# A change to a kernel

A Trainium2 kernel in Tile. Each change is traced through the code before it is run; then its result is given, and at the end why.

## The inputs

From the reference program:

~~~python
D_MODEL = 1024
BATCH = 1
SEQ = 256
DEPTH = 2
N_EVEN = (DEPTH + 1) // 2
N_ODD = DEPTH // 2
D_FF = 2816
RMS_EPS = 1e-6
MIX_WIDTH = D_MODEL
GMLP_WIDTH = MIX_WIDTH // 2
GMLP_GROUPS = 4
GMLP_GROUP_DIM = GMLP_WIDTH // GMLP_GROUPS
GMLP_CHUNK = 128
MOBA_WIDTH = MIX_WIDTH - GMLP_WIDTH
MOBA_HEAD_DIM = 128
MOBA_HEADS = MOBA_WIDTH // MOBA_HEAD_DIM
MOBA_BLOCK = 256
MOBA_TOPK = 3
MOBA_Q_CHUNK = 64
ROPE_THETA = 500000.0
ROT_DIM = MOBA_HEAD_DIM // 4
HYB_IN_WIDTH = 2 * GMLP_WIDTH + 3 * MOBA_WIDTH
CONV_WIDTH = 3
CONV_DIM = D_MODEL
NEG_INF = -1e30
kernel_name = 'hybrid_gmlp_moba_shortconv_macaron'
_drawn_inputs = setup_inputs
def setup_inputs(seed: int = 0) -> dict:
    key = jax.random.key(seed)
    ks = jax.random.split(key, 16)
    def nrm(k, shape, fan_in):
        return jax.random.normal(k, shape, jnp.float32) * (fan_in ** -0.5)
    def gain(k, shape):
        return 1.0 + 0.02 * jax.random.normal(k, shape, jnp.float32)
    return {
        'x': jax.random.normal(ks[0], (BATCH, SEQ, D_MODEL), jnp.float32),
        'positions': jnp.broadcast_to(jnp.arange(SEQ, dtype=jnp.int32)[None, :], (BATCH, SEQ)),
        'ffn_norm': gain(ks[1], (DEPTH, 2, D_MODEL)),
        'ffn_w_gate': nrm(ks[2], (DEPTH, 2, D_MODEL, D_FF), D_MODEL),
        'ffn_w_up': nrm(ks[3], (DEPTH, 2, D_MODEL, D_FF), D_MODEL),
        'ffn_w_down': nrm(ks[4], (DEPTH, 2, D_FF, D_MODEL), D_FF),
        'mix_norm': gain(ks[5], (DEPTH, D_MODEL)),
        'hyb_w_in': nrm(ks[6], (N_EVEN, D_MODEL, HYB_IN_WIDTH), D_MODEL),
        'gmlp_v_norm': gain(ks[7], (N_EVEN, GMLP_WIDTH)),
        'gmlp_w_s': nrm(ks[8], (N_EVEN, GMLP_GROUPS, GMLP_CHUNK, GMLP_CHUNK), GMLP_CHUNK),
        'gmlp_b_s': 1.0 + 0.1 * jax.random.normal(ks[9], (N_EVEN, GMLP_GROUPS, GMLP_CHUNK), jnp.float32),
        'hyb_w_out': nrm(ks[10], (N_EVEN, MIX_WIDTH, D_MODEL), MIX_WIDTH),
        'conv_w_in': nrm(ks[11], (N_ODD, D_MODEL, 3 * CONV_DIM), D_MODEL),
        'conv_w': nrm(ks[12], (N_ODD, CONV_WIDTH, CONV_DIM), CONV_WIDTH),
        'conv_w_out': nrm(ks[13], (N_ODD, CONV_DIM, D_MODEL), CONV_DIM),
        'final_norm': gain(ks[14], (D_MODEL,)),
    }
def setup_inputs(seed=0):
    import zlib
    import numpy as np
    out = dict(_drawn_inputs(seed))
    spreads = {}
    factors = {'ffn_norm': 2.903, 'gmlp_v_norm': 24.603, 'final_norm': 8.257, 'gmlp_b_s': 3.157}
    for name, (base, spread) in spreads.items():
        noise = np.random.default_rng([zlib.crc32(name.encode()), seed]).standard_normal(out[name].shape)
        drawn = base * np.exp(spread * noise) if base else spread * noise
        out[name] = jnp.asarray(drawn.astype(out[name].dtype))
    for name, factor in factors.items():
        out[name] = (out[name] * factor).astype(out[name].dtype)
    return out
~~~

## The kernel

This version passes the check below. Parts that the changes do not touch are left out, as marked.

~~~python
import math
from contextlib import ExitStack
import numpy as np
import concourse.bass as bass
import concourse.tile as tile
from concourse import mybir
from concourse._compat import with_exitstack
F32 = mybir.dt.float32
FR = mybir.dt.float32r
I32 = mybir.dt.int32
AF = mybir.ActivationFunctionType
ALU = mybir.AluOpType
AX = mybir.AxisListType
PSUM = bass.MemoryType.PSUM
P = 128
S = 256
NT = S // P
D = 1024
KB = D // P
FF = 2816
FB = FF // P
EPS = 1e-6
H = 4
HD = 128
HALF = 16
NEG = -1e30
RAW_BUFS = 5
HI_BUFS = 4
LO_BUFS = 4
AHEAD = 3
ORDER = "nnsnsnsnssnsnsnsnsnssnsssn"
class Item:
    def __init__(self, loads, split, sums=(), drop=None):
        self.loads, self.sums, self.split = loads, sums, split
        self.drop = [split] if drop is None else drop
class Weights:
    def __init__(self, nc, pool, items):
        self.nc, self.pool, self.items = nc, pool, items
        self.src = [load for item in items for load in item.loads]
        self.loaded = self.summed = self.highs = self.lows = self.used = 0
        self.raw, self.parts, self.queue = {}, {}, []
        self.free = [f"raw{i}" for i in range(RAW_BUFS)]
    def load_piece(self, i, s, e):
        name, src = self.src[i]
        if name not in self.raw:
            tag = self.free.pop(0)
            self.raw[name] = self.pool.tile(list(src.shape), F32, tag=tag, bufs=1, name="raw"), tag
            self.loaded = i + 1
        self.nc.sync.dma_start(self.raw[name][0][:, s:e], src[:, s:e])
    def load(self):
        while self.loaded < len(self.src) and self.free:
            self.load_piece(self.loaded, 0, self.src[self.loaded][1].shape[1])
    def tile(self, i):
        return self.raw[self.items[i].split][0]
    def part(self, i, tag):
        parts = self.parts.setdefault(i, {})
        if tag not in parts:
            parts[tag] = self.pool.tile(list(self.tile(i).shape), FR, tag=tag,
                                        bufs=HI_BUFS if tag == "whi" else LO_BUFS, name=f"{tag}{i}")
        return parts[tag]
    def sums(self, n):
        while self.summed < min(len(self.items), n):
            for dst, x, y, op in self.items[self.summed].sums:
                self.nc.vector.tensor_tensor(self.raw[dst][0], self.raw[x][0], self.raw[y][0], op=op)
            self.summed += 1
    def high(self, i, s, e):
        self.nc.scalar.activation(self.part(i, "whi")[:, s:e], self.tile(i)[:, s:e], AF.Copy)
        self.highs = i + 1
    def low(self, i, s, e):
        hi, lo, raw = self.part(i, "whi"), self.part(i, "wlo"), self.tile(i)
        self.nc.vector.tensor_tensor(lo[:, s:e], raw[:, s:e], hi[:, s:e].bitcast(F32), op=ALU.subtract)
        self.lows = i + 1
        if e == raw.shape[1]:
            for name in self.items[i].drop:
                self.free.append(self.raw.pop(name)[1])
            self.load()
    def afterwards(self, fn):
        self.queue.append(fn)
    def catch_up(self):
        n = min(len(self.items), self.used + AHEAD)
        while self.highs < n:
            self.sums(self.highs + 1)
            self.high(self.highs, 0, self.tile(self.highs).shape[1])
        self.flush(min(len(self.items), self.used + AHEAD - 1))
        self.sums(self.used + AHEAD + 1)
    def flush(self, n=None):
        while self.lows < (self.highs if n is None else n):
            self.low(self.lows, 0, self.tile(self.lows).shape[1])
        queue, self.queue = self.queue, []
        for fn in queue:
            fn()
    def next(self, later=False):
        i = self.used
        self.used += 1
        if not later:
            self.catch_up()
        parts = self.parts.pop(i)
        return parts["whi"], parts["wlo"]
@with_exitstack
def block_kernel(ctx: ExitStack, tc: tile.TileContext, a, out):
    nc = tc.nc
    const = ctx.enter_context(tc.tile_pool(name="const", bufs=1))
    wpool = ctx.enter_context(tc.tile_pool(name="w", bufs=1))
    act = ctx.enter_context(tc.tile_pool(name="act", bufs=1))
    psum = ctx.enter_context(tc.tile_pool(name="psum", bufs=1, space=PSUM))
    ctx.enter_context(tc.manual_schedule())
    turns = {"ps": 0, "m": 0}
    def ps(i=None):
        if i is None:
            i = turns["ps"] = (turns["ps"] + 1) % 3
        return psum.tile([P, 2, 512], F32, tag=f"ps{i}", bufs=1, name="ps")
    def misc(i=None):
        if i is None:
            i = turns["m"] = (turns["m"] + 1) % 2
        return psum.tile([P, 512], F32, tag=f"m{i}", bufs=1, name="misc")
    def cols(w):
        return w.rearrange("(kb p) c -> p kb c", p=P)
    names = iter(range(1 << 20))
    def chunk(src):
        name = next(names)
        return Item([(name, src)], name)
    def plain_unit(g, u, c):
        for k in range(0, KB, 4):
            for w in (g, u):
                yield chunk(w[:, k:k + 4, c])
    def sum_unit(g, u, c):
        b11, b12, b21, b22 = (next(names) for _ in range(4))
        lo, hi = slice(0, 4), slice(4, 8)
        yield Item([(b11, u[:, lo, c])], b11, drop=[])
        yield Item([(b12, g[:, lo, c])], b11, [(b11, b11, b12, ALU.subtract)], drop=[])
        yield Item([(b22, g[:, hi, c])], b11, [(b11, b11, b22, ALU.subtract)], drop=[])
        yield Item([], b22, drop=[])
        yield Item([], b12, [(b12, b12, b22, ALU.add)], drop=[b12, b22])
        yield Item([(b21, u[:, hi, c])], b21, drop=[])
        yield Item([], b11, [(b11, b11, b21, ALU.add)], drop=[b11, b21])
    def unit_cols(j):
        return slice(256 + j * 512, 256 + (j + 1) * 512)
    def ffn_items(l, s, natural):
        g, u, d = (cols(a[n][l, s]) for n in ("ffn_w_gate", "ffn_w_up", "ffn_w_down"))
        yield chunk(g[:, :, :256])
        yield chunk(u[:, :, :256])
        plain = (i for j in (0, 2, 4) for i in plain_unit(g, u, unit_cols(j)))
        sums = (i for j in (1, 3) for i in sum_unit(g, u, unit_cols(j)))
        for c in ORDER:
            yield next(plain if c == "n" else sums)
        if natural:
            for c in range(2):
                for f in range(0, FB, 4):
                    yield chunk(d[:, f:min(f + 4, FB), c * 512:(c + 1) * 512])
        else:
            for dp in range(KB // 2):
                for f in range(0, FB, 8):
                    yield chunk(d[:, f:min(f + 8, FB), dp * 256:(dp + 1) * 256])
    def all_items():
        yield from ffn_items(0, 0, False)
        w = cols(a["hyb_w_in"][0])
        u = 0
        for c in (2, 3, 1, None, 4, None):
            if c is None:
                yield chunk(w[:, :, u * 256:(u + 1) * 256])
                u += 1
            else:
                for k in range(0, KB, 4):
                    yield chunk(w[:, k:k + 4, c * 512:(c + 1) * 512])
        w = cols(a["hyb_w_out"][0])
        for c in range(4):
# ... lines 167 to 177 left out
    W = Weights(nc, wpool, list(all_items()))
    ident = const.tile([P, P], F32, name="ident")
# ... lines 180 to 182 left out
    ones = const.tile([P, P], F32, name="ones")
    nc.vector.memset(ones, 1.0)
    causal = const.tile([P, NT * P], F32, name="causal")
# ... lines 186 to 188 left out
    warm = const.tile([P, 1], F32, name="warm")
    gains = {}
    def gain_rows(dma, sources):
        rows = act.tile([P, P], F32, tag="rows", bufs=2, name="rows")
        nc.vector.memset(rows, 0.0)
        r0 = 0
        for _, v in sources:
            dma.dma_start(rows[r0:r0 + v.shape[0]], v)
            r0 += v.shape[0]
        def columns():
            m = misc(1)
            nc.tensor.transpose(m[:, :P], rows, ident)
            g = const.tile([P, r0], F32, name=f"gains_{sources[0][0]}")
            nc.vector.tensor_copy(g, m[:, :r0])
            c = 0
            for name, v in sources:
                gains[name] = g[:, c:c + v.shape[0]]
                c += v.shape[0]
        return columns
    def gain(name, i):
        return gains[name][:, i:i + 1]
    def mm_t(dst, w, x, start, stop):
        whi, wlo = w
        nc.tensor.matmul(dst, whi, x, start=start, stop=False, skip_group_check=True)
        nc.tensor.matmul(dst[:, :S], wlo, x[:, :S], start=False, stop=stop, skip_group_check=True)
    def mm_run(dst, ws, xs, start, stop):
        n = len(xs)
        for k in range(0, n, 2):
            for i in (k, k + 1):
                nc.tensor.matmul(dst, ws[i][0], xs[i], start=start and i == 0, stop=False, skip_group_check=True)
            for i in (k, k + 1):
                nc.tensor.matmul(dst[:, :S], ws[i][1], xs[i][:, :S], start=False, stop=stop and i == n - 1,
                                 skip_group_check=True)
    def mm_s(dst, w, x, start, stop):
        whi, wlo = w
        nc.tensor.matmul(dst[:, :S], whi, x[:, :S], start=start, stop=False, skip_group_check=True)
        nc.tensor.matmul(dst[:, :S], whi, x[:, S:], start=False, stop=False, skip_group_check=True)
        nc.tensor.matmul(dst[:, :S], wlo, x[:, :S], start=False, stop=stop, skip_group_check=True)
    def mm_n(dst, x, w, start, stop):
        (whi, wlo), (xhi, xlo) = w, x
        nc.tensor.matmul(dst, xhi, whi, start=start, stop=False, skip_group_check=True)
        nc.tensor.matmul(dst, xhi, wlo, start=False, stop=False, skip_group_check=True)
        nc.tensor.matmul(dst, xlo, whi, start=False, stop=stop, skip_group_check=True)
    def rsqrt(dst, src, scale, bias=EPS):
        n = src.shape[-1]
        def tmp(name, dtype=F32):
            return act.tile([P, n], dtype, tag=f"rs_{name}{n}", bufs=1, name=f"rs_{name}")
        v, h, q, z = tmp("v"), tmp("h", I32), tmp("q"), tmp("z")
        nc.vector.tensor_scalar(v, src, scale, bias, op0=ALU.mult, op1=ALU.add)
# ... lines 238 to 248 left out
    def rsqrt_root(dst, src, scale, bias):
        v, q, y = (act.tile([P, 1], F32, tag=f"rr_{name}", bufs=1, name=f"rr_{name}") for name in "vqy")
        nc.scalar.activation(y, src, AF.Sqrt, scale=scale, bias=bias)
        nc.vector.tensor_scalar(v, src, scale, bias, op0=ALU.mult, op1=ALU.add)
        nc.vector.reciprocal(y, y)
        nc.vector.scalar_tensor_tensor(q, y, -0.5, y, op0=ALU.mult, op1=ALU.mult)
        nc.vector.tensor_tensor(q, q, v, op=ALU.mult)
        nc.vector.scalar_tensor_tensor(dst, q, 1.5, y, op0=ALU.add, op1=ALU.mult)
    def half(t, b):
        return t[:, b * S:(b + 1) * S]
    xT = [const.tile([P, 2 * S], F32, name=f"xT{c}") for c in range(KB // 2)]
    class Norm:
        def __init__(self, gain_of):
            self.gain_of = gain_of
            self.x = [None] * KB
            self.acc = act.tile([P, 2 * S], F32, tag="acc", bufs=1, name="acc")
            self.sums = self.rstd = self.rbc = None
        def parts(self, c, src):
            for b in range(2):
                d = 2 * c + b
                self.x[d] = act.tile([P, 2 * S], FR, tag=f"x{d}", name=f"x{d}")
                nc.scalar.activation(half(self.x[d], 0), half(src, b), AF.Copy, scale=self.gain_of(d))
            for b in range(2):
                d = 2 * c + b
                hi, lo = half(self.x[d], 0), half(self.x[d], 1)
                nc.vector.scalar_tensor_tensor(lo, half(src, b), self.gain_of(d), hi.bitcast(F32),
                                               op0=ALU.mult, op1=ALU.subtract)
        def squares(self, c):
            if c == 0:
                nc.scalar.activation(self.acc, xT[c], AF.Square)
            else:
                sq = act.tile([P, 2 * S], F32, tag="sq", bufs=2, name="sq")
                nc.scalar.activation(sq, xT[c], AF.Square)
                nc.vector.tensor_tensor(self.acc, self.acc, sq, op=ALU.add)
            if c == KB // 2 - 1:
                self.sums = act.tile([P, S], F32, tag="sums", bufs=1, name="sums")
                nc.vector.tensor_tensor(self.sums, half(self.acc, 0), half(self.acc, 1), op=ALU.add)
        def column(self):
            m = misc()
            for t in range(NT):
                nc.tensor.matmul(m[:, t:t + 1], self.sums[:, t * P:(t + 1) * P], ones[:, :1], start=True, stop=True)
            self.rstd = act.tile([P, NT], F32, tag="rstd", bufs=1, name="rstd")
            rsqrt(self.rstd, m[:, :NT], 1.0 / D)
            self.diag = act.tile([P, NT, P], F32, tag="sums", bufs=1, name="diag")
            for t in range(NT):
                nc.vector.tensor_scalar(self.diag[:, t], ident, self.rstd[:, t:t + 1], None, op0=ALU.mult)
        def broadcast(self):
            m = misc()
            nc.tensor.matmul(m[:, :S], ones, self.diag.rearrange("p t i -> p (t i)"), start=True, stop=True)
            self.rbc = act.tile([P, 1, S], F32, tag="rbc", bufs=1, name="rbc")
            nc.scalar.activation(self.rbc[:, 0], m[:, :S], AF.Copy)
            self.rbc2 = self.rbc.to_broadcast([P, 2, S])
    def residual(norm, y, scale):
        for c in y:
            for b in range(2):
                nc.vector.scalar_tensor_tensor(pair(xT[c]), y[c][:, :, b * S:(b + 1) * S], scale, pair(xT[c]),
                                               op0=ALU.mult, op1=ALU.add)
        for c in y:
            norm.parts(c, xT[c])
    def pair(t):
        return t.rearrange("p (b s) -> p b s", b=2)
    def big(name, dtype=F32):
        return act.tile([P, 2, 512], dtype, tag="h", bufs=11, name=name)
    def split(src, j, late=False):
        x = big(f"hx{j}", FR)
        hi, lo = x[:, :, :S], x[:, :, S:]
        nc.scalar.activation(hi, pair(src), AF.Copy)
        def low():
            nc.vector.tensor_tensor(lo, pair(src), hi.bitcast(F32), op=ALU.subtract)
        if late:
            W.afterwards(low)
        else:
            low()
        return [x[:, b] for b in range(2)]
    def copied(p, tag):
        r = act.tile([P, 2 * S], F32, tag=tag, bufs=2, name=tag)
        nc.scalar.activation(pair(r), p, AF.Copy)
        return r
    def added(p, tag):
        r = copied(p[:, :, S:], tag)
        nc.vector.tensor_tensor(pair(r), pair(r), p[:, :, :S], op=ALU.add)
        return r
    def by_token(x, row, tag):
        r = x if len(x.shape) == 2 else act.tile([P, 2 * S], F32, tag=tag, bufs=2, name=tag)
        nc.vector.tensor_tensor(pair(r), pair(x) if len(x.shape) == 2 else x, row.to_broadcast([P, 2, S]),
                                op=ALU.mult)
        return r
    def wcol(w, k, c):
        return w[0][:, k, c * P:(c + 1) * P], w[1][:, k, c * P:(c + 1) * P]
    def t_step(tiles, k, x, start, stop, mm=mm_t):
        for w, p in tiles:
            for b in range(2):
                mm(p[:, b], wcol(w, k, b), x, start, stop)
    def open_pairs(xs, order=range(KB), mm=mm_t):
        tiles = [(W.next(later=i > 0), ps()) for i in range(2)]
        W.flush(W.used + 1)
        order = list(order)
        for k in order:
            t_step(tiles, k, xs[k], k == order[0], k == order[-1], mm)
        return [p for _, p in tiles]
    def t_pair(xs, mid=None, mm=None, p=None):
        w, p = W.next(), p or ps()
        for b in range(2):
            if b and mid is not None:
                mid()
            if mm is None:
                mm_run(p[:, b], [wcol(w, k, b) for k in range(len(xs))], xs, True, True)
                continue
            for k in range(len(xs)):
                mm(p[:, b], wcol(w, k, b), xs[k], k == 0, k == len(xs) - 1)
        return p
    def out_projection(h, norm, order):
        ys = open_pairs(h, order)
        W.catch_up()
        residual(norm, dict(enumerate(ys)), 1.0)
        done = range(2)
        for c in range(2, KB // 2):
            y = t_pair(h)
            for d in done:
                norm.squares(d)
            residual(norm, {c: y}, 1.0)
            done = [c]
        norm.squares(c)
    class Sums:
        def __init__(self, norm):
            self.norm, self.parts = norm, []
        def gained(self):
            self.xg = [big(f"xg{k}").rearrange("p a (b s) -> p (a b) s", b=2) for k in range(2)]
            for d in range(KB):
                nc.scalar.activation(self.xg[d // 4][:, d % 4], half(xT[d // 2], d % 2), AF.Copy,
                                     scale=self.norm.gain_of(d))
            self.tmp = [big(f"xs{i}") for i in range(2)]
        def x(self, t, k):
            return self.xg[k][:, :, t * P:(t + 1) * P]
        def make(self, i):
            f = [self.tmp[j // 2][:, j % 2].rearrange("p (b i) -> p b i", b=4) for j in range(4)]
            if i == 0:
                nc.vector.tensor_tensor(f[0], self.x(1, 1), self.x(1, 0), op=ALU.subtract)
            elif i == 1:
                nc.vector.scalar_tensor_tensor(f[1], f[0], -1.0, self.x(0, 0), op0=ALU.mult, op1=ALU.subtract)
            elif i == 2:
                nc.vector.tensor_tensor(f[2], self.x(0, 1), f[1], op=ALU.add)
            else:
                nc.vector.tensor_tensor(f[3], self.x(1, 0), self.x(0, 0), op=ALU.subtract)
            r = big(f"xp{i}", FR)
            src = self.tmp[i // 2][:, i % 2]
            nc.scalar.activation(r[:, 0], src, AF.Copy)
            nc.vector.tensor_tensor(r[:, 1], src, r[:, 0].bitcast(F32), op=ALU.subtract)
            self.parts.append([[r[:, j, k * P:(k + 1) * P] for j in range(2)] for k in range(4)])
    room = {}
    def ffn(norm, nxt, hooks=None, opened=None, squares=None):
        h = [None] * FB
        later = []
        def run_later():
            fn = later.pop(0) if later else None
            if fn is not None:
                fn()
        def gated(g, u):
            s, v = (by_token(x, norm.rbc, tag) for x, tag in ((g, "ev_g"), (u, "ev_u")))
            nc.scalar.activation(s, s, AF.Silu)
            nc.vector.tensor_tensor(v, s, v, op=ALU.mult)
            h[:2] = split(v, 0, True)
        def turned(v, f, n):
            def turn(q):
                m = misc(1)
                for b in range(2):
                    for t in range(NT):
                        o = (2 * q + b) * P
                        nc.tensor.transpose(m[:, b * S + t * P:b * S + (t + 1) * P], v[t][:, o:o + P], ident)
                h[f + 2 * q:f + 2 * q + 2] = split(m, f + 2 * q)
            later.extend([None] * n + [lambda: turn(0)] + [None] * (2 - n) + [lambda: turn(1)])
        def x_at(t, d):
            return tuple(half(norm.x[d], j)[:, t * P:(t + 1) * P] for j in range(2))
        def times(u, t, dst, src):
            nc.vector.scalar_tensor_tensor(dst, u, norm.rstd[:, t:t + 1], src, op0=ALU.mult, op1=ALU.mult)
        def silu(dst, g, t):
            nc.scalar.activation(dst, g, AF.Silu, scale=norm.rstd[:, t:t + 1])
        def plain(f):
            p, s = [None, None], []
            for i in range(2):
                for j in range(2):
                    w = W.next()
                    if i == 0:
                        p[j] = ps((last + 2 * j) % 3)
                    for kk in range(4):
                        for t in range(NT):
                            mm_n(p[j][:, t], x_at(t, 4 * i + kk), (w[0][:, kk], w[1][:, kk]), i + kk == 0, i + kk == 4)
                    if i and j == 0:
                        for t in range(NT):
                            s.append(act.tile([P, 512], F32, tag="ev_g", bufs=2, name="s"))
                            silu(s[t], p[0][:, t], t)
                    if i and j == 1:
                        v = [act.tile([P, 512], F32, tag="ev_u", bufs=2, name="v") for t in range(NT)]
                        for t in range(NT):
                            times(p[1][:, t], t, v[t], s[t])
                        turned(v, f, 1)
                    yield
        def summed(f):
            p, b = ps((last + 1) % 3), misc(0)
            a, c = p[:, 0], p[:, 1]
            if "sums" not in room:
                room["sums"] = act.tile([P, 4, 512], F32, tag="xn", bufs=1, name="r")
            p1, s0, s1 = (room["sums"][:, i] for i in range(3))
            def product(dst, x, first, last):
                w = W.next()
                for kk in range(4):
                    mm_n(dst, x(kk), (w[0][:, kk], w[1][:, kk]), first and kk == 0, last and kk == 3)
            def add(dst, x, y):
                nc.vector.tensor_tensor(dst, x, y, op=ALU.add)
            product(a, lambda k: x_at(0, k), True, True)
            nc.scalar.activation(p1, a, AF.Copy)
            yield
            product(c, lambda k: xs.parts[0][k], True, True)
            add(s1, p1, c)
            yield
            product(b, lambda k: xs.parts[1][k], True, True)
            add(s0, p1, b)
            yield
            product(c, lambda k: xs.parts[2][k], False, True)
            add(s0, s0, c)
            silu(s0, s0, 0)
            yield
            product(b, lambda k: xs.parts[3][k], False, True)
            add(s1, s1, b)
            silu(s1, s1, 1)
            yield
            product(a, lambda k: x_at(0, 4 + k), False, True)
            times(a, 0, s0, s0)
            yield
            product(b, lambda k: x_at(1, 4 + k), False, True)
            add(p1, p1, b)
            times(p1, 1, s1, s1)
            turned([s0, s1], f, 2)
            yield
        last = turns["ps"]
        xs = Sums(norm)
        pairs = opened or open_pairs(norm.x)
        if not opened:
            xs.gained()
            xs.make(0)
            xs.make(1)
        g0, u0 = (added(p, tag) for p, tag in zip(pairs, ("ev_g", "ev_u")))
        W.catch_up()
        turns["ps"] = (last + 2) % 3
        steps = {"n": (i for j in (0, 2, 4) for i in plain(2 + 4 * j)),
                 "s": (i for j in (1, 3) for i in summed(2 + 4 * j))}
        def first():
            gated(g0, u0)
        if opened:
            head = {0: [squares, xs.gained], 1: [norm.column, lambda: xs.make(0)], 2: [norm.broadcast, first],
                    3: [lambda: xs.make(1)]}
        else:
            head = {0: [norm.column], 1: [norm.broadcast], 2: [first]}
        head[5], head[6] = [lambda: xs.make(2)], [lambda: xs.make(3)]
        for i, kind in enumerate(ORDER):
            next(steps[kind])
            run_later()
            for fn in head.get(i, ()):
                fn()
            if hooks and i in hooks:
                hooks[i]()
        later[:] = [fn for fn in later if fn is not None]
        if nxt is None:
            return h, run_later
        for c in range(KB // 2):
            y = ps()
            for f0 in range(0, FB, 8):
                w = W.next()
                for b in range(2):
                    run_later()
                    n = min(8, FB - f0)
                    mm_run(y[:, b], [wcol(w, i, b) for i in range(n)], h[f0:f0 + n], f0 == 0, f0 + n == FB)
            residual(nxt, {c: y}, 0.5)
            nxt.squares(c)
        return None
    small = {}
    def load_small():
        small["turn"] = gain_rows(nc.sync, [
            ("mix", a["mix_norm"].rearrange("l (b p) -> (l b) p", p=P)),
            ("vn", a["gmlp_v_norm"].rearrange("l (b p) -> (l b) p", p=P)),
            ("cw", a["conv_w"].rearrange("l i (b p) -> (l i b) p", p=P))])
        pos = small["pos"] = const.tile([P, NT], I32, name="pos_i")
        nc.sync.dma_start(pos, a["positions"][0].rearrange("(t p) -> p t", p=P))
        invf = small["invf"] = const.tile([P, HALF], F32, name="invf")
        nc.sync.dma_start(invf, bass.AP(tensor=a["inv_freq"].tensor, offset=a["inv_freq"].offset,
                                        ap=[[0, P], [1, HALF]]))
        w_s = small["w"] = act.tile([P, H, P], F32, tag="sq", bufs=2, name="w_s")
        nc.sync.dma_start(w_s, a["gmlp_w_s"][0].rearrange("g t s -> t g s"))
        b_bc = small["b"] = act.tile([P, H, P], F32, tag="z", bufs=2, name="b_bc")
# ... lines 538 to 541 left out
    def v3(x):
        return x.rearrange("p (t i) -> p t i", t=NT)
    def angles():
        n = NT * HALF
        def tmp(name):
            return const.tile([P, n], F32, name=name)
        posf = const.tile([P, NT, 1], F32, name="posf")
# ... lines 549 to 570 left out
    def sines():
        ang, ng = small["ang"]
        sn, cs = (const.tile([P, NT * HALF], F32, name=name) for name in ("sin1", "cos1"))
        nc.scalar.activation(sn, ang, AF.Sin)
        nc.scalar.activation(cs, ng, AF.Sin)
        small["sc"] = sn, cs
    def tables():
        sn, cs = small["sc"]
        cc = const.tile([P, NT, 1, 2, HALF], F32, name="cos2")
        ss = const.tile([P, NT, 1, 2, HALF], F32, name="sin2")
        for j in range(2):
            nc.vector.tensor_copy(cc[:, :, 0, j], v3(cs))
        nc.vector.tensor_scalar(ss[:, :, 0, 0], v3(sn), -1.0, None, op0=ALU.mult)
        nc.vector.tensor_copy(ss[:, :, 0, 1], v3(sn))
        small["rot"] = cc, ss
    def turn_small():
        wp = misc(1)
        for g in range(H):
            nc.tensor.transpose(wp[:, g * P:(g + 1) * P], small["w"][:, g], ident)
        w_t = small["wt"] = act.tile([P, H, P], F32, tag="z", bufs=2, name="w_t")
        nc.scalar.activation(w_t.rearrange("p g t -> p (g t)"), wp, AF.Copy)
    turn = gain_rows(nc.scalar, [("ffn", a["ffn_norm"].rearrange("l s (b p) -> (l s b) p", p=P))])
    nc.scalar.activation(warm, ones[:, :1], AF.Silu)
    xin = act.tile([P, NT, D], F32, tag="xn", bufs=1, name="xin")
    x_src = a["x"][0].rearrange("(t p) d -> p t d", p=P)
    def load_x(c):
        nc.sync.dma_start(xin[:, :, c * S:(c + 1) * S], x_src[:, :, c * S:(c + 1) * S])
    load_x(0)
    for c in range(KB // 2):
        W.load_piece(0, 2 * c, 2 * c + 2)
        for j in ((1,), (2, 3), (), ())[c]:
            load_x(j)
        W.load_piece(1, 2 * c, 2 * c + 2)
    W.load_piece(2, 0, 4)
    m = misc()
    for _ in range(6):
        nc.tensor.matmul(m[:, :P], ones, ones, start=True, stop=True)
    turn()
    norm = Norm(lambda d: gain("ffn", d))
    turned = []
    def turn_x(c, p):
        for b in range(2):
            for t in range(NT):
                nc.tensor.transpose(p[:, b * S + t * P:b * S + (t + 1) * P],
                                    xin[:, t, (2 * c + b) * P:(2 * c + b + 1) * P], ident)
        turned.append(p)
    def prepare(c):
        s, e = 2 * c, 2 * c + 2
        W.high(0, s, e)
        W.low(0, s, e)
        norm.parts(c, turned[c])
        W.high(1, s, e)
        W.low(1, s, e)
    for c in range(2):
        turn_x(c, misc())
        prepare(c)
    opened = [(tuple(W.part(i, tag) for tag in ("whi", "wlo")), ps()) for i in range(2)]
    for k in range(KB):
        t_step(opened, k, norm.x[k], k == 0, k == KB - 1)
        if k == 1:
            p = ps()
            for c in range(2, KB // 2):
                turn_x(c, p[:, c - 2])
            for c in range(2, KB // 2):
                prepare(c)
    for _ in opened:
        W.next(later=True)
    for c in (2, 3):
        nc.vector.tensor_copy(xT[c], turned[c])
    W.high(2, 0, 4)
    W.low(2, 0, 4)
    for c in (0, 1):
        nc.scalar.activation(xT[c], turned[c], AF.Copy)
    def squares():
        for c in range(KB // 2):
            norm.squares(c)
    def start_hybrid():
        sines()
        turn_small()
    nxt = Norm(lambda d: gain("mix", d))
    ffn(norm, nxt, {8: load_small, 13: angles, 21: lambda: small["turn"](), 22: start_hybrid, 23: tables}, [p for _, p in opened], squares)
    norm = nxt
    last = turns["ps"]
    def hps(i):
        turns["ps"] = (last + 1 + i) % 3
        return ps(turns["ps"])
    def project(i, mid=None):
        p = hps(i)
        for c in range(2):
            w = W.next()
            for kk in range(4):
                k = 4 * c + kk
                for t in range(NT):
                    mm_n(p[:, t], tuple(half(norm.x[k], j)[:, t * P:(t + 1) * P] for j in range(2)),
                         (w[0][:, kk], w[1][:, kk]), k == 0, k == KB - 1)
            if c == 0 and mid is not None:
                mid()
        return p
    def scaled(p, name, func=AF.Copy):
        r = big(name)
        for t in range(NT):
            nc.scalar.activation(r[:, t], p[:, t], func, scale=norm.rstd[:, t:t + 1])
        return [r[:, t] for t in range(NT)]
    def rotary(xs):
        cc, ss = small["rot"]
        for t, x in enumerate(xs):
            v = x.rearrange("p (h e) -> p h e", h=H)
            rot = v[:, :, :2 * HALF].rearrange("p h (j i) -> p h j i", j=2)
            ta = act.tile([P, H, 2, HALF], F32, tag="rot_a", bufs=2, name="rot_a")
            tb = act.tile([P, H, 2, HALF], F32, tag="rot_b", bufs=2, name="rot_b")
            nc.vector.tensor_tensor(ta, rot, cc[:, t].to_broadcast([P, H, 2, HALF]), op=ALU.mult)
            for j in range(2):
                nc.vector.tensor_tensor(tb[:, :, j], rot[:, :, 1 - j], ss[:, t, :, j].to_broadcast([P, H, HALF]),
                                        op=ALU.mult)
            nc.vector.tensor_tensor(rot, ta, tb, op=ALU.add)
    def heads_t(xs, name, i):
        r, p = big(name), hps(i)
        for t, x in enumerate(xs):
            for h in range(H):
                nc.tensor.transpose(p[:, t, h * P:(h + 1) * P], x[:, h * P:(h + 1) * P], ident)
        for t in range(NT):
            nc.scalar.activation(r[:, t], p[:, t], AF.Copy)
        return [r[:, t] for t in range(NT)]
# ... lines 694 to 696 left out
    def take_q():
        state["q"] = scaled(q_ps, "q")
        rotary(state["q"])
    k_ps = project(1, take_q)
    norm.broadcast()
    def take_k():
        state["k"] = scaled(k_ps, "k")
        rotary(state["k"])
        state["qt"] = heads_t(state["q"], "qT", 0)
# ... lines 706 to 708 left out
    ssq = act.tile([P, NT], F32, tag="ssq", name="ssq")
    for t in range(NT):
        junk = act.tile([P, 512], F32, tag="ev_g", bufs=2, name="junk")
# ... lines 712 to 714 left out
    def scores():
# ... lines 716 to 725 left out
        for pr, sp, t, n in ((pr0[:, 0], s0p, 0, 4), (pr1[:, 0], s1p[:, 0], 1, 2), (pr1[:, 1], s1p[:, 1], 1, 2)):
# ... lines 727 to 730 left out
            mx = act.tile([P, H], F32, tag="mx", bufs=3, name="mx")
            sm = act.tile([P, H], F32, tag="sm", bufs=3, name="sm")
# ... lines 733 to 738 left out
        r2 = act.tile([P, NT], F32, tag="vrstd", name="vrstd")
# ... lines 740 to 742 left out
    def normalize():
        for t, n, pr, sm in groups:
            nc.vector.reciprocal(sm[:, :n], sm[:, :n])
            nc.vector.tensor_tensor(pr, pr, sm[:, :n, None].to_broadcast([P, n, (t + 1) * P]), op=ALU.mult)
    def gate(p):
        u = act.tile([P, 2 * S], F32, tag="ev_u", bufs=2, name="u")
        nc.vector.tensor_tensor(pair(u), p[:, :, :S], norm.rbc2, op=ALU.mult)
        nc.scalar.activation(u, u, AF.Gelu_apprx_tanh)
        return u
    def gated(c, u):
        nc.vector.tensor_tensor(mixed[c], mixed[c], u, op=ALU.mult)
        return split(mixed[c], f"c{c}")
    u_ps = t_pair(norm.x, scores, mm_s, hps(0))
    u0 = gate(u_ps)
# ... lines 757 to 796 left out
    def attend():
        o_ps = [misc(), misc()]
        for c in range(2):
            p = o_ps[c]
            for b in range(2):
                h = 2 * c + b
                hs = slice(h * P, (h + 1) * P)
                nc.tensor.matmul(half(p, b), v_sb[0][:, hs], pt_a[c][:, b], start=True, stop=False)
                nc.tensor.matmul(p[:, b * S + P:(b + 1) * S], v_sb[1][:, hs], pt_b[:, h], start=False, stop=True)
        for c in range(2):
            heads.extend(split(o_ps[c], f"c{c + 2}"))
    def mix_and_attend():
        mix()
        attend()
# ... lines 811 to 813 left out
    nxt = Norm(lambda d: gain("ffn", KB + d))
    out_projection(cat, nxt, (0, 1, 4, 5, 6, 7, 2, 3))
    norm = nxt
    nxt = Norm(lambda d: gain("ffn", 2 * KB + d))
    ffn(norm, nxt)
    norm = nxt
    nxt = Norm(lambda d: gain("mix", KB + d))
    ffn(norm, nxt)
    norm = nxt
    conv = []
    def convolve(c, cp, xp, r2):
        z = act.tile([P, 2, S + 2], F32, tag="z", bufs=2, name="z")
# ... lines 826 to 836 left out
        nc.vector.tensor_tensor(pair(y), pair(y), norm.rbc2, op=ALU.mult)
        return y
    def conv_pair():
        return t_pair(norm.x, mm=mm_s)[:, :, :S]
    first = []
# ... lines 842 to 850 left out
    r2bc = act.tile([P, S], F32, tag="sums", bufs=1, name="r2bc")[:, None, :]
    nc.vector.tensor_tensor(r2bc, norm.rbc, norm.rbc, op=ALU.mult)
# ... lines 853 to 862 left out
    nxt = Norm(lambda d: gain("ffn", 3 * KB + d))
    out_projection(conv, nxt, range(KB))
    norm = nxt
    g_bc = [act.tile([P, 512], F32, tag="z", bufs=2, name=f"g_bc{c}") for c in range(2)]
    def load_final():
        for c in range(2):
            nc.sync.dma_start(g_bc[c], bass.AP(tensor=a["final_norm"].tensor,
                                               offset=a["final_norm"].offset + c * 512, ap=[[0, P], [1, 512]]))
    def back():
        for c in range(2):
            p2 = ps(1 + c)
            for t in range(NT):
                p = p2[:, t]
                for j in range(4):
                    src = xT[2 * c + j // 2][:, (j % 2) * S + t * P:(j % 2) * S + (t + 1) * P]
                    nc.tensor.transpose(p[:, j * P:(j + 1) * P], src, ident)
            for t in range(NT):
                p = p2[:, t]
                nc.vector.tensor_copy(xn[:, t, c * 512:(c + 1) * 512], p)
    h, run_later = ffn(norm, None, {8: load_final})
    xn = act.tile([P, NT, D], F32, tag="xn", bufs=1, name="xn")
    def down(y, w, f0, fs, t, lo, hi):
        ts_ = slice(t * P, (t + 1) * P)
        for f in fs:
            mm_n(y, tuple(half(h[f], j)[:, ts_] for j in range(2)), (w[0][:, f - f0, lo:hi], w[1][:, f - f0, lo:hi]),
                 f == 0, f == FB - 1)
    def finish(y, t, lo, hi, part):
        o = xn[:, t, lo:hi]
        nc.vector.scalar_tensor_tensor(o, y, 0.5, o, op0=ALU.mult, op1=ALU.add)
        junk = act.tile([P, 512], F32, tag="ev_g", bufs=2, name="junk")
        nc.scalar.activation(junk[:, :hi - lo], o, AF.Square, accum_out=part)
    def gained(t, lo, hi):
        nc.vector.tensor_tensor(xn[:, t, lo:hi], xn[:, t, lo:hi], g_bc[lo // 512][:, lo % 512:(hi - 1) % 512 + 1], op=ALU.mult)
    sums = [act.tile([P, 4], F32, tag="ssq_f", bufs=2, name=f"ssq_f{t}") for t in range(NT)]
    base = [act.tile([P, 1], F32, tag="base", bufs=2, name=f"base{t}") for t in range(NT)]
    rf = [act.tile([P, 1], F32, tag="rfin", bufs=2, name=f"rfin{t}") for t in range(NT)]
    blocks = [range(f, min(f + 4, FB)) for f in range(0, FB, 4)]
    p0 = ps(0)
# ... lines 901 to 920 left out
    last = [(fs, W.next()) for fs in blocks[3:]]
    for t in range(NT):
        for j, (y, lo, hi) in enumerate(y1[t]):
# ... lines 924 to 931 left out
            else:
                rsqrt_root(rf[t], sums[t][:, 1 + j:2 + j], 1.0 / D, base[t])
                o = act.tile([P, 512], F32, tag="sq", bufs=2, name="out_a")
                nc.scalar.activation(o, xn[:, t, :512], AF.Copy, scale=rf[t])
                nc.sync.dma_start(out[0, t * P:(t + 1) * P, :512], o)
                o = act.tile([P, 512], F32, tag="ev_u", bufs=2, name="out_b")
# ... lines 938 to 942 left out
_INS = ["x", "positions", "ffn_norm", "ffn_w_gate", "ffn_w_up", "ffn_w_down", "mix_norm", "hyb_w_in", "gmlp_v_norm",
        "gmlp_w_s", "gmlp_b_s", "hyb_w_out", "conv_w_in", "conv_w", "conv_w_out", "final_norm"]
def kernel(**inputs):
# ... lines 946 to 949 left out
    def give(name, v):
        arrays[f"in_{name}"] = v
        args[name] = nc.dram_tensor(f"in_{name}", v.shape, mybir.dt.from_np(v.dtype), kind="ExternalInput").ap()
# ... lines 953 to 955 left out
    out = nc.dram_tensor("out", (1, S, D), F32, kind="ExternalOutput").ap()
# ... lines 957 to 961 left out
~~~

## The check

Each version is built for the chip and then run in the instruction-level simulator with its race detector on. The run must end, and the outputs must be finite and agree with the reference within bounds. A version can fail by a data race, a semaphore race, a deadlock, NaN or inf, wrong values, a read of memory that it has not written, or a refusal by the build. The simulator fills memory that was never written with NaN and refuses most reads of bytes that still belong to an earlier tile. Tile gives a tile its slot at its first write; tiles of one tag take their slots in the order in which the code first writes them, while other ready work may be reordered; a deadlock over slots is found when the kernel is built.

## Change 1, to the kernel above

~~~diff
--- before.py
+++ after.py
@@ -28,7 +28,8 @@
 HI_BUFS = 4
 LO_BUFS = 4
 AHEAD = 3
-ORDER = "nnsnsnsnssnsnsnsnsnssnsssn"
+ORDERS = {"first": ((0, 1, 2, 4), (3,), "nnnsnnsnnsnnsnnsnnsnnsn"),
+          "other": ((0, 2, 4), (1, 3), "nnsnsnsnssnsnsnsnsnssnsssn")}
 class Item:
     def __init__(self, loads, split, sums=(), drop=None):
         self.loads, self.sums, self.split = loads, sums, split
@@ -44,12 +45,16 @@
         name, src = self.src[i]
         if name not in self.raw:
             tag = self.free.pop(0)
-            self.raw[name] = self.pool.tile(list(src.shape), F32, tag=tag, bufs=1, name="raw"), tag
+            shape = [P, src[0].shape[1], sum(part.shape[2] for part in src)]
+            self.raw[name] = self.pool.tile(shape, F32, tag=tag, bufs=1, name="raw"), tag
             self.loaded = i + 1
-        self.nc.sync.dma_start(self.raw[name][0][:, s:e], src[:, s:e])
+        at = 0
+        for part in src:
+            self.nc.sync.dma_start(self.raw[name][0][:, s:e, at:at + part.shape[2]], part[:, s:e])
+            at += part.shape[2]
     def load(self):
         while self.loaded < len(self.src) and self.free:
-            self.load_piece(self.loaded, 0, self.src[self.loaded][1].shape[1])
+            self.load_piece(self.loaded, 0, self.src[self.loaded][1][0].shape[1])
     def tile(self, i):
         return self.raw[self.items[i].split][0]
     def part(self, i, tag):
@@ -116,7 +121,7 @@
     def cols(w):
         return w.rearrange("(kb p) c -> p kb c", p=P)
     names = iter(range(1 << 20))
-    def chunk(src):
+    def chunk(*src):
         name = next(names)
         return Item([(name, src)], name)
     def plain_unit(g, u, c):
@@ -126,23 +131,24 @@
     def sum_unit(g, u, c):
         b11, b12, b21, b22 = (next(names) for _ in range(4))
         lo, hi = slice(0, 4), slice(4, 8)
-        yield Item([(b11, u[:, lo, c])], b11, drop=[])
-        yield Item([(b12, g[:, lo, c])], b11, [(b11, b11, b12, ALU.subtract)], drop=[])
-        yield Item([(b22, g[:, hi, c])], b11, [(b11, b11, b22, ALU.subtract)], drop=[])
+        yield Item([(b11, [u[:, lo, c]])], b11, drop=[])
+        yield Item([(b12, [g[:, lo, c]])], b11, [(b11, b11, b12, ALU.subtract)], drop=[])
+        yield Item([(b22, [g[:, hi, c]])], b11, [(b11, b11, b22, ALU.subtract)], drop=[])
         yield Item([], b22, drop=[])
         yield Item([], b12, [(b12, b12, b22, ALU.add)], drop=[b12, b22])
-        yield Item([(b21, u[:, hi, c])], b21, drop=[])
+        yield Item([(b21, [u[:, hi, c]])], b21, drop=[])
         yield Item([], b11, [(b11, b11, b21, ALU.add)], drop=[b11, b21])
     def unit_cols(j):
         return slice(256 + j * 512, 256 + (j + 1) * 512)
     def ffn_items(l, s, natural):
         g, u, d = (cols(a[n][l, s]) for n in ("ffn_w_gate", "ffn_w_up", "ffn_w_down"))
-        yield chunk(g[:, :, :256])
-        yield chunk(u[:, :, :256])
-        plain = (i for j in (0, 2, 4) for i in plain_unit(g, u, unit_cols(j)))
-        sums = (i for j in (1, 3) for i in sum_unit(g, u, unit_cols(j)))
-        for c in ORDER:
-            yield next(plain if c == "n" else sums)
+        for k in range(0, KB, 4):
+            yield chunk(g[:, k:k + 4, :256], u[:, k:k + 4, :256])
+        plain, summed, order = ORDERS["other" if l or s else "first"]
+        steps = {"n": (i for j in plain for i in plain_unit(g, u, unit_cols(j))),
+                 "s": (i for j in summed for i in sum_unit(g, u, unit_cols(j)))}
+        for c in order:
+            yield next(steps[c])
         if natural:
             for c in range(2):
                 for f in range(0, FB, 4):
@@ -298,6 +304,11 @@
             self.rbc = act.tile([P, 1, S], F32, tag="rbc", bufs=1, name="rbc")
             nc.scalar.activation(self.rbc[:, 0], m[:, :S], AF.Copy)
             self.rbc2 = self.rbc.to_broadcast([P, 2, S])
+    def x_at(norm, t, d):
+        return tuple(half(norm.x[d], j)[:, t * P:(t + 1) * P] for j in range(2))
+    def opening(norm, p, k, w):
+        for t in range(NT):
+            mm_n(p[:, t], x_at(norm, t, k), (w[0][:, k % 4], w[1][:, k % 4]), k == 0, k == KB - 1)
     def residual(norm, y, scale):
         for c in y:
             for b in range(2):
@@ -398,27 +409,20 @@
     room = {}
     def ffn(norm, nxt, hooks=None, opened=None, squares=None):
         h = [None] * FB
-        later = []
+        later, free = [], [0]
         def run_later():
             fn = later.pop(0) if later else None
             if fn is not None:
                 fn()
-        def gated(g, u):
-            s, v = (by_token(x, norm.rbc, tag) for x, tag in ((g, "ev_g"), (u, "ev_u")))
-            nc.scalar.activation(s, s, AF.Silu)
-            nc.vector.tensor_tensor(v, s, v, op=ALU.mult)
-            h[:2] = split(v, 0, True)
+        def turn(v, f, q, m):
+            for b in range(2):
+                for t in range(NT):
+                    o = (2 * q + b) * P
+                    nc.tensor.transpose(m[:, b * S + t * P:b * S + (t + 1) * P], v[t][:, o:o + P], ident)
+            h[f:f + 2] = split(m, f)
         def turned(v, f, n):
-            def turn(q):
-                m = misc(1)
-                for b in range(2):
-                    for t in range(NT):
-                        o = (2 * q + b) * P
-                        nc.tensor.transpose(m[:, b * S + t * P:b * S + (t + 1) * P], v[t][:, o:o + P], ident)
-                h[f + 2 * q:f + 2 * q + 2] = split(m, f + 2 * q)
-            later.extend([None] * n + [lambda: turn(0)] + [None] * (2 - n) + [lambda: turn(1)])
-        def x_at(t, d):
-            return tuple(half(norm.x[d], j)[:, t * P:(t + 1) * P] for j in range(2))
+            fns = [lambda q=q: turn(v, f + 2 * q, q, misc(1 - q * free[0])) for q in range(2)]
+            later.extend([None] * n + fns[:1] + [None] * (2 - n) + fns[1:])
         def times(u, t, dst, src):
             nc.vector.scalar_tensor_tensor(dst, u, norm.rstd[:, t:t + 1], src, op0=ALU.mult, op1=ALU.mult)
         def silu(dst, g, t):
@@ -429,10 +433,10 @@
                 for j in range(2):
                     w = W.next()
                     if i == 0:
-                        p[j] = ps((last + 2 * j) % 3)
+                        p[j] = ps((last + 2 + j) % 3)
                     for kk in range(4):
                         for t in range(NT):
-                            mm_n(p[j][:, t], x_at(t, 4 * i + kk), (w[0][:, kk], w[1][:, kk]), i + kk == 0, i + kk == 4)
+                            mm_n(p[j][:, t], x_at(norm, t, 4 * i + kk), (w[0][:, kk], w[1][:, kk]), i + kk == 0, i + kk == 4)
                     if i and j == 0:
                         for t in range(NT):
                             s.append(act.tile([P, 512], F32, tag="ev_g", bufs=2, name="s"))
@@ -455,7 +459,7 @@
                     mm_n(dst, x(kk), (w[0][:, kk], w[1][:, kk]), first and kk == 0, last and kk == 3)
             def add(dst, x, y):
                 nc.vector.tensor_tensor(dst, x, y, op=ALU.add)
-            product(a, lambda k: x_at(0, k), True, True)
+            product(a, lambda k: x_at(norm, 0, k), True, True)
             nc.scalar.activation(p1, a, AF.Copy)
             yield
             product(c, lambda k: xs.parts[0][k], True, True)
@@ -472,42 +476,57 @@
             add(s1, s1, b)
             silu(s1, s1, 1)
             yield
-            product(a, lambda k: x_at(0, 4 + k), False, True)
+            product(a, lambda k: x_at(norm, 0, 4 + k), False, True)
             times(a, 0, s0, s0)
             yield
-            product(b, lambda k: x_at(1, 4 + k), False, True)
+            product(b, lambda k: x_at(norm, 1, 4 + k), False, True)
             add(p1, p1, b)
             times(p1, 1, s1, s1)
             turned([s0, s1], f, 2)
             yield
-        last = turns["ps"]
+        last = (turns["ps"] + (1 if opened else 0)) % 3
         xs = Sums(norm)
-        pairs = opened or open_pairs(norm.x)
-        if not opened:
+        if opened:
+            p0 = opened
+        else:
+            p0 = ps()
+            for k in range(KB):
+                if k % 4 == 0:
+                    w = W.next(later=k > 0)
+                opening(norm, p0, k, w)
+            W.flush(W.used + 2)
             xs.gained()
             xs.make(0)
+            norm.column()
             xs.make(1)
-        g0, u0 = (added(p, tag) for p, tag in zip(pairs, ("ev_g", "ev_u")))
-        W.catch_up()
-        turns["ps"] = (last + 2) % 3
-        steps = {"n": (i for j in (0, 2, 4) for i in plain(2 + 4 * j)),
-                 "s": (i for j in (1, 3) for i in summed(2 + 4 * j))}
         def first():
-            gated(g0, u0)
+            s = act.tile([P, NT, S], F32, tag="ev_g", bufs=2, name="s")
+            v = act.tile([P, NT, S], F32, tag="ev_u", bufs=2, name="v")
+            for t in range(NT):
+                silu(s[:, t], p0[:, t, :S], t)
+            for t in range(NT):
+                times(p0[:, t, S:], t, v[:, t], s[:, t])
+            later.extend([None] * (not opened) + [lambda: turn([v[:, t] for t in range(NT)], 0, 0, misc(1))])
         if opened:
-            head = {0: [squares, xs.gained], 1: [norm.column, lambda: xs.make(0)], 2: [norm.broadcast, first],
-                    3: [lambda: xs.make(1)]}
+            head = {0: [squares, xs.gained], 1: [norm.column, lambda: xs.make(0)], 2: [first], 3: [lambda: xs.make(1)]}
         else:
-            head = {0: [norm.column], 1: [norm.broadcast], 2: [first]}
+            W.catch_up()
+            head = {0: [first]}
         head[5], head[6] = [lambda: xs.make(2)], [lambda: xs.make(3)]
-        for i, kind in enumerate(ORDER):
+        turns["ps"] = (last + 1) % 3
+        plain_units, sum_units, order = ORDERS["first" if opened else "other"]
+        steps = {"n": (i for j in plain_units for i in plain(2 + 4 * j)),
+                 "s": (i for j in sum_units for i in summed(2 + 4 * j))}
+        for i, kind in enumerate(order):
             next(steps[kind])
             run_later()
             for fn in head.get(i, ()):
                 fn()
             if hooks and i in hooks:
                 hooks[i]()
-        later[:] = [fn for fn in later if fn is not None]
+        rest = [fn for fn in later if fn is not None]
+        later[:] = [None, lambda: [fn() for fn in rest[:-2]]] + rest[-2:]
+        free[0] = 1
         if nxt is None:
             return h, run_later
         for c in range(KB // 2):
@@ -597,10 +616,9 @@
         nc.sync.dma_start(xin[:, :, c * S:(c + 1) * S], x_src[:, :, c * S:(c + 1) * S])
     load_x(0)
     for c in range(KB // 2):
-        W.load_piece(0, 2 * c, 2 * c + 2)
+        W.load_piece(c // 2, 2 * (c % 2), 2 * (c % 2) + 2)
         for j in ((1,), (2, 3), (), ())[c]:
             load_x(j)
-        W.load_piece(1, 2 * c, 2 * c + 2)
     W.load_piece(2, 0, 4)
     m = misc()
     for _ in range(6):
@@ -615,25 +633,25 @@
                                     xin[:, t, (2 * c + b) * P:(2 * c + b + 1) * P], ident)
         turned.append(p)
     def prepare(c):
-        s, e = 2 * c, 2 * c + 2
-        W.high(0, s, e)
-        W.low(0, s, e)
+        i, s = c // 2, 2 * (c % 2)
+        W.high(i, s, s + 2)
+        W.low(i, s, s + 2)
         norm.parts(c, turned[c])
-        W.high(1, s, e)
-        W.low(1, s, e)
     for c in range(2):
         turn_x(c, misc())
         prepare(c)
-    opened = [(tuple(W.part(i, tag) for tag in ("whi", "wlo")), ps()) for i in range(2)]
+    opened = ps()
+    p = ps()
+    for c in range(2, KB // 2):
+        turn_x(c, p[:, c - 2])
     for k in range(KB):
-        t_step(opened, k, norm.x[k], k == 0, k == KB - 1)
+        if k in (0, 4):
+            w = [W.part(k // 4, tag) for tag in ("whi", "wlo")]
+        opening(norm, opened, k, w)
         if k == 1:
-            p = ps()
-            for c in range(2, KB // 2):
-                turn_x(c, p[:, c - 2])
             for c in range(2, KB // 2):
                 prepare(c)
-    for _ in opened:
+    for _ in range(2):
         W.next(later=True)
     for c in (2, 3):
         nc.vector.tensor_copy(xT[c], turned[c])
@@ -648,7 +666,7 @@
         sines()
         turn_small()
     nxt = Norm(lambda d: gain("mix", d))
-    ffn(norm, nxt, {8: load_small, 13: angles, 21: lambda: small["turn"](), 22: start_hybrid, 23: tables}, [p for _, p in opened], squares)
+    ffn(norm, nxt, {4: load_small, 12: angles, 14: lambda: small["turn"](), 20: start_hybrid, 21: tables}, opened, squares)
     norm = nxt
     last = turns["ps"]
     def hps(i):
~~~

### Trace

1. Hunks in order.
 - `ORDER` becomes `ORDERS`, with a "first" layout (4 plain units, 1 summed unit, 23 steps) and an "other" layout (26 steps).
 - `load_piece` and `load` take a list of sources per raw tile (tags raw0 to raw4).
 - `chunk(*src)` and `sum_unit` wrap their sources.
 - `ffn_items` opens with two chunks of four k rows, gate and up side by side.
 - `x_at` and `opening` become shared functions of the kernel.
 - In `ffn`, `turn` is reshaped and `misc(1 - q*free[0])` chooses m0 or m1.
 - Plain PSUM slots become `(last + 2 + j) % 3`.
 - `first()` now makes its own `s` (ev_g) and `v` (ev_u), with no `broadcast`.
 - `later` is rebuilt after the loop.
 - The start-up loads, `prepare`, the opening and the hook indices change.

2. Raw tiles. For item 0, `shape = [P, src[0].shape[1], sum(...)]` is [128, 4, 512], or 4·512·4 = 8192 bytes per partition. The old [128, 8, 256] is the same size. The two DMAs of each call write columns 0:256 and 256:512 of its rows, so the calls for rows 0:2 and 2:4 together cover the tile. A single-source chunk gives `src` as a 1-tuple, and `[1][0].shape[1]` reads its k count. The lists in `sum_unit` index the same way. Closed.

3. Step counts. The string "nnnsnnsnnsnnsnnsnnsnnsn" holds 3 + 6·2 + 1 = 16 n and 7 s. Plain units 0, 1, 2, 4 give 4·4 = 16 yields, and the summed unit gives 7. Items and steps draw from the same string. `"other" if l or s else "first"` agrees with `opened`, which only the first call passes. The largest hook index, 21, is below 23. Closed.

4. Start-up. `prepare(0)` splits rows 0:2 of item 0. `prepare(1)` splits rows 2:4, where `e == raw.shape[1]` drops the raw tile and refills. `opening` for k = 0..3 uses x0 to x3 and item 0's parts. At k = 1, `prepare(2)` and `prepare(3)` write x4 to x7 and item 1's parts, and k = 4 looks those up afterwards. Each of `opened[:, 0]` and `opened[:, 1]` is its own 512-column bank, with start at k = 0 and stop at k = 7. Nothing is read before it is written.

5. PSUM slots in the first ffn. `opened = ps()` takes ps1 and `p = ps()` takes ps2, so `turns["ps"]` is 2 and `last` is (2+1)%3 = 0. Plain units take ps2 and then ps0; the summed unit takes ps1. ps2's earlier reader `nc.vector.tensor_copy(xT[c], turned[c])` is written before `ffn`, so that slot is released. ps1 holds `p0`, which `first()` reads at head 2, and the summed unit first writes ps1 at step 3. The written order is therefore right, provided `first()` can run.

6. Can `first()` run? It first writes an ev_g tile: `s = act.tile([P, NT, S], F32, tag="ev_g", bufs=2, name="s")`. The trips that precede it with order "nnns" are:
 - Step 0: plain (i=0, j=0), matmuls into p[0]. Head 0: squares, gained.
 - Step 1: plain (0, 1), matmuls into p[1]. Head 1: column, which writes `rstd`.
 - Step 2: plain (1, 0). The branch `if i and j == 0` is taken: two ev_g tiles s[0] and s[1] are created and written by `silu(s[t], p[0][:, t], t)`. Both ev_g slots are now filled.
 - Head 2: `[first]`, whose `silu(s[:, t], p0[:, t, :S], t)` writes a third ev_g tile.
 The third tile needs s[0] released. The only reader of s[0] is `times(p[1][:, t], t, v[t], s[t])` in plain (1, 1), which is step 4, written later.

7. Could step 4's `times` run before `first()` all the same? It writes `v[t]`, tag ev_u with bufs=2. In written order the ev_u first writes are `first()`'s `v`, then the plain unit's v[0] and v[1]. Tiles of a tag are first written in that order, so v[0] comes after `times(p0[:, t, S:], t, v[:, t], s[:, t])` in `first()`. That instruction reads `first()`'s `s`. The cycle is: first.s waits for a slot held by s[0] or s[1]; those are freed by step 4's times; that times follows first.v; and first.v needs first.s. Reordering of other ready work does not break it.

8. The engine queues give the same cycle, and `tc.manual_schedule()` is in force. On the Vector queue, `first()`'s `times` stands ahead of step 4's `times`; the Trainium skill states that the Vector and Scalar queues are strict FIFO. On TensorE, step 3's `product(a, ...)` needs ps1, still held by `p0` until `first()` reads it. Step 4's matmuls, which finish p[1], stand behind step 3, and the skill has matmuls start and complete in program order. Two further edges thus close the same loop.

9. Was the old order clear of this? There it was "nnsn": the third n came at index 3, after head 2. `gated` took ev_g and ev_u before any plain `s` existed. The removed "s" at index 2 is what kept `first()` ahead of the plain unit's ev_g tiles.

10. The "other" layout: p0 = ps(last+1), head 0 is `first`, and plain (1, 0) is at index 3. `first()`'s `s` takes one ev_g slot ahead of the plain pair and is read at once by its own `times`. Its `v` is turned by `[None, turn]` at steps 1 and 2, before plain (1, 1) at step 5. No cycle here.

11. Remainder of `later` in the first ffn. The plain unit at f=10 ends at step 16, with turns at steps 17 and 19. The summed unit (f=14) ends at 21 and the last plain unit (f=18) at 22. What is left is [t14, t16, t18, t20]. The down loop runs nothing, then t14 and t16, then t18 before it reads h[8:16], and t20 before h[16:22]. h[0:8] is already filled. With `free[0] = 1` the q=1 turns use m0, whose summed product is finished by then. Closed.

12. `diag` without `broadcast`: it is written in `column` and never read by the ffn norms, so it is released after its writes and the next "sums" tile can take the slot. `rsqrt` is partly left out; nothing here depends on it.

13. Weighing. The ev_g cycle in the first ffn lies on printed lines, holds on every schedule, and is met at head 2 of the first feed-forward. It is a slot deadlock, which the build finds before any value is computed. No other fault turned up that would come earlier. The forecast is a deadlock.

Verdict before the run: it deadlocks (chance of passing: 4 in 100).

### Result

The version deadlocked.

~~~text
DeadlockException: Deadlock detected!
Tile ps_400 (needed by I-409, InstMatmult from kernel.py::235) is waiting for a slot of tag 'ps1' of pool 'psum' (bufs=1); all of that tag's slots are held by ps_153.
Tile s_394 (needed by I-396, InstActivation from kernel.py::429) is waiting for a slot of tag 'ev_g' of pool 'act' (bufs=2); all of that tag's slots are held by s_390, s_392.
Tile raw_407 (needed by I-408, InstDMACopy from kernel.py::53) is waiting for a slot of tag 'raw2' of pool 'w' (bufs=1); all of that tag's slots are held by raw_237.
If the tiles on a line above must be live at the same time, raise bufs= for their tag or give some of them another tag.
  line 975, in kernel: with tile.TileContext(nc) as tc:
~~~

## Trying a fix

Steps 6 to 8 found it: s_394 is the tile of `first()`, while s_390 and s_392 are the plain unit's pair. ps_400 waits for `p0` (ps_153), and raw_407 waits behind the same Vector queue. `first` must precede index 2, directly after `norm.column`.

~~~diff
--- before.py
+++ after.py
@@ -509,5 +509,5 @@
             later.extend([None] * (not opened) + [lambda: turn([v[:, t] for t in range(NT)], 0, 0, misc(1))])
         if opened:
-            head = {0: [squares, xs.gained], 1: [norm.column, lambda: xs.make(0)], 2: [first], 3: [lambda: xs.make(1)]}
+            head = {0: [squares, xs.gained], 1: [norm.column, first, lambda: xs.make(0)], 3: [lambda: xs.make(1)]}
         else:
             W.catch_up()
~~~

At head 1 `rstd` is written, and `first()` takes its ev_g slot before the plain pair; its `times` frees it, and ps1 is released before step 3. Its turn moves to step 2, ahead of the plain ev_u pair. Tag "h" reaches about 10 of 11 tiles by head 6. The column uses m0 and the turn m1. A second fault in the left-out tail, where the PSUM rotation changed, is the remaining risk. Chance of passing: 77 in 100.

The patched version passed the check.

The run confirms that `first` at head 1 ends the slot cycle; it proves the left-out tail only in the simulator, since the patched version was not run on a chip. The patch cures the fault and gives up the written place of `first()` behind trip 2. "`first` must precede index 2" is too strong: another tag for its `s` would also take it out of the `ev_g` cycle, untested.

## Why change 1 failed

The deciding rule comes from the check's text: tiles of one tag are first written in written order, and a new one waits while earlier tiles hold all the slots. The waiting tile gets a slot only if at least one holder's last reader does not depend on the tile that waits. Before the change, `added` took an `ev_g` and an `ev_u` slot ahead of the whole loop, so no plain `s` could come first, and `gated`, whose last instruction on the `ev_g` tile frees its slot, was written at head 2, before the plain pair at index 3.

On a chip. The build stops while the instructions are being ordered, so no program exists and nothing reaches a chip.

The trace in hindsight. Step 6 decided it, naming the third `ev_g` tile; steps 7 and 8 closed the loop. Step 12 holds for the feed-forward norms: after the change `ffn` calls no `broadcast`, and the printed call after `k_ps = project(1, take_q)` serves the mix norm. Step 9 is wrong in one detail: in the old code `added` took the `ev_g` and `ev_u` slots before the loop, and `gated` worked in place on those tiles, since `by_token` reuses a two-dimensional `x`; its conclusion about the order stands. The pass of the patched version bears out steps 2, 5, 10 and 11 for the simulator: raw shapes, PSUM turns, the "other" layout and the `m0` turns. No second fault showed.

To carry over. When a change reorders software-pipelined steps or moves a tile's first write, list for each tag with few slots the first writes in written order, and check for each tile that finds all slots held that at least one holder's last reader does not depend, through data, another slot, a tag's order of first writes or the order of an engine's queue, on the first writer of the tile that waits. A last reader that is written after that first writer is the place to look first.
